# A change to a kernel

A Trainium2 kernel in raw Bass. Each change is traced through the code before it is run; then its result is given, and at the end why.

## The inputs

From the reference program:

~~~python
D_MODEL = 1024
BATCH = 1
SEQ = 512
DEPTH = 2
N_MIXERS = 2
N_RWKV_LAYERS = (DEPTH + N_MIXERS - 1) // N_MIXERS
N_DIFF_LAYERS = DEPTH // N_MIXERS
NORM_EPS = 1e-6
RW_HEAD = 64
RW_HEADS = D_MODEL // RW_HEAD
RW_WIDTH = RW_HEADS * RW_HEAD
RW_N_PROJ = 4
RW_N_MIX = 6
DECAY_LORA = max(32, int(round(1.8 * D_MODEL ** 0.5 / 32)) * 32)
ICLR_LORA = max(32, int(round(1.8 * D_MODEL ** 0.5 / 32)) * 32)
GN_EPS = 64e-5
DA_HEADS = 8
DA_QK_DIM = D_MODEL // DA_HEADS // 2
DA_V_DIM = 2 * DA_QK_DIM
DA_WIDTH = DA_HEADS * DA_V_DIM
DA_SUBLN_EPS = 1e-5
ROPE_THETA = 10000.0
Q_BLOCK = 128
PLE_DIM = 256
N_A_LAYERS = DEPTH // 2
N_B_LAYERS = DEPTH - N_A_LAYERS
CONV_WIDTH = 3
N_HEADS = 8
HEAD_DIM = 64
ATT_WIDTH = N_HEADS * HEAD_DIM
RMS_EPS = 1e-6
_drawn_inputs = setup_inputs
def setup_inputs(seed=0):
    out = dict(first_inputs(seed))
    for name, value in second_inputs(seed + 1).items():
        if name != "x":
            out[name + "_2"] = value
    return out
def setup_inputs(seed=0):
    import zlib
    import numpy as np
    out = dict(_drawn_inputs(seed))
    spreads = {}
    factors = {'rw_w1': 8.0,
     'rw_w2': 8.0,
     'rw_ln_b': 4.214,
     'da_lq1': 5.644,
     'da_lk1': 8.0,
     'da_lq2': 4.533,
     'da_lk2': 7.668,
     'pe_norm': 3.185,
     'norm_kv_2': 8.0,
     'norm_b_2': 7.831,
     'norm_f_2': 2.868}
    for name, (base, spread) in spreads.items():
        noise = np.random.default_rng([zlib.crc32(name.encode()), seed]).standard_normal(out[name].shape)
        drawn = base * np.exp(spread * noise) if base else spread * noise
        out[name] = __import__('jax').numpy.asarray(drawn.astype(out[name].dtype))
    for name, factor in factors.items():
        out[name] = (out[name] * factor).astype(out[name].dtype)
    return out
~~~

## The kernel

This version passes the check below. Parts that the changes do not touch are left out, as marked.

~~~python
import math
from contextlib import ExitStack
import numpy as np
import concourse.bass as bass
from concourse import mybir
P = 128
F32 = mybir.dt.float32
F32R = mybir.dt.float32r
ALU = mybir.AluOpType
ACT = mybir.ActivationFunctionType
AX = mybir.AxisListType
TOK = 512
DM = 1024
NT = DM // P
# ... lines 15 to 28 left out
(G_RW, MU_R, MU_K, MU_V, MU_G, MU_W, MU_A, W0, A0, K_K, K_A, R_K, LN_W, LN_B, G_DA,
# ... lines 30 to 81 left out
RUN_K, RUN_R, RUN_V, RUN_GATE = (2, 8), (10, 16), (18, 24), (26, 32)
# ... lines 83 to 100 left out
        self.eng, self.sem, self.n, self.trip = eng, sem, 0, None
# ... lines 102 to 122 left out
def emit(nc, ctx, a, out):
# ... lines 124 to 181 left out
    (MV,) = over(x_at, [("mix_v", [P, NT, TOK])])
# ... lines 183 to 226 left out
    def sem(name):
        if name not in made:
            made[name] = ctx.enter_context(nc.semaphore(name))
        return made[name]
# ... lines 231 to 243 left out
    def bonus_product(j):
        return (KEEP[:, :], MV[:, 5, :], MV[:, 6, :], MV[:, 7, :],
# ... lines 246 to 265 left out
    def low_ready(eng, count):
        first = RUN_R[0] + 2
# ... lines 268 to 281 left out
    def _(sp):
# ... lines 283 to 360 left out
        sp.wait_ge(sem("mix_done"), 4 * NT)
# ... lines 362 to 530 left out
    def _(pe):
# ... lines 532 to 597 left out
        for n in range(NT):
            if n >= 4:
                pe.wait_ge(sem("ple_kept"), n - 3)
            elif n < 2:
# ... lines 602 to 611 left out
        kept = (("ple_kept", 4), ("kk_squared", 0), ("r_kept", NT), ("v_kept", 2 * NT), ("gate_kept", 3 * NT))
        def rw_slot(s, middle=None):
            run, j = divmod(s, NT)
            low_ready(pe, RUN_K[0] + s + 1)
            name, first = kept[(s - 4) // NT + 1] if s >= 4 else kept[0]
            pe.wait_ge(sem(name), s - 3 - first if s >= 4 else first + s + 1)
            for k in range(NT):
                if j == 0:
                    pe.wait_ge(sem("act_ready"), A_K + NT * run + k + 1)
                last = split_product(BANK[s % 4], s % 2, lambda w, k=k: w[:, k, :], k, k == 0, k == NT - 1)
                if j == NT - 1 and k < NT - 1:
                    last.then_inc(sem("a_free"), 1)
                if k == 3 and middle is not None:
                    middle()
            last.then_inc(sem("mm_done"), 1)
        low, up = slice(0, CH), slice(CH, P)
        def lora_in(k):
            for n, (mix, rows_) in enumerate(((MIXW, low), (MIXA, up))):
                m = pe.matmul(BANK[6][rows_, :], LW1[:, n, k, :], mix[:, k, :], start=(k == 0), stop=(k == NT - 1),
                              skip_group_check=True)
            m.then_inc(sem("lora_mm"), 1)
        def lora_out(j):
            if j == 0:
                pe.wait_ge(sem("lora_act"), 2)
            else:
                pe.wait_ge(sem("sig_done"), 2 * j)
            for n, rows_ in enumerate((low, up)):
                m = pe.matmul(BANK[4 + n], LW2[rows_, j * P:(j + 1) * P], LT[rows_, :], start=True, stop=True)
            m.then_inc(sem("z_mm"), 1)
        def kk_sums(b):
            pe.wait_ge(sem("kk_squared"), 4 * b + 4)
            for j in range(4 * b, 4 * b + 4):
                m = head_sum(BANK[7], TMP[:, j % 4, :], j)
            m.then_inc(sem("kk_mm"), 1)
        pe.wait_ge(sem("tables_in"), 64)
        for j in range(NT):
            if j < 4:
                rw_slot(j)
            else:
                rw_slot(j, lambda j=j: lora_out(2 * (j - 4)))
            if j == 2:
                pe.wait_ge(sem("lora_in"), 64)
            if j in (2, 3):
                pe.wait_ge(sem("lora_mix"), 8 * (j - 1))
                for k in range(4 * (j - 2), 4 * (j - 1)):
                    lora_in(k)
            if j >= 4:
                lora_out(2 * (j - 4) + 1)
            if j == 0:
                for k in range(2):
                    turn_p(1, k, 4 + k)
            if j == 3:
                pe.wait_ge(sem("small_done"), 6)
            if j == 4:
                kk_sums(0)
        def kk_spread(j):
            if j == 0:
                pe.wait_ge(sem("kk_rstd"), 4)
            else:
                pe.wait_ge(sem("kk_unit"), j)
            head_spread(BANK[6], SPREADHR, RKC, j).then_inc(sem("kk_bcast"), 1)
        def block_a(j):
            pe.wait_ge(sem("el_done"), j + 1)
            if j:
                pe.wait_ge(sem("a_kept"), j)
            for m in range(TT):
                o = slice(m * CH, (m + 1) * CH)
                for q, rows_ in enumerate((low, up)):
                    for h, hp in enumerate((low, up)):
                        c = 2 * m + q
                        last = pe.matmul(BANK[4 + h][rows_, o], NKX[hp, 0, j, chunk(c)], KRX[hp, 0, j, chunk(c)],
                                         start=True, stop=True, skip_group_check=True)
            last.then_inc(sem("a_mm"), 1)
        def bonus_sums(b):
            pe.wait_ge(sem("bonus_mul"), 4 * b + 4)
            if b == 0:
                pe.wait_ge(sem("kk_rstd"), 1)
            for j in range(4 * b, 4 * b + 4):
                m = head_sum(BANK[7], bonus_product(j), j)
            m.then_inc(sem("bonus_mm"), 1)
# ... lines 692 to 705 stand in the diff
            if j >= 2:
                pe.wait_ge(sem("v_stacked"), 4 * (j - 1))
            turn_four(BANK[6 - 2 * (j % 2)], [TMP[:, j % 2, t * P:(t + 1) * P] for t in range(TT)]).then_inc(sem("v_turn_mm"), 1)
        def bonus_spread(j):
            if j == 0:
                pe.wait_ge(sem("bonus_kept"), 2)
            if j >= 2:
# ... lines 713 to 723 stand in the diff
                if j == 2:
                    pe.wait_ge(sem("a_kept"), NT)
                turn_v(j - 1)
                bonus_spread(j - 2)
        for j in range(NT):
            rw_slot(3 * NT + j)
            if j == 0:
                turn_v(NT - 1)
            if j < 2:
                bonus_spread(NT - 2 + j)
        XB, NKB, SB, YB = (BANK[0], BANK[1]), BANK[2], BANK[5], (BANK[6], BANK[7])
        WB, UB = (BANK[3], BANK[4]), (BANK[4], BANK[3])
        pe.wait_ge(sem("gate_kept"), NT - 2)
        pe.wait_ge(sem("v_stacked"), 4 * NT)
        pe.wait_ge(sem("bonus_v"), NT)
        def tile_cols(j):
            return slice(j * CH, (j + 1) * CH)
        def products(c, g):
            n = 2 * c + g
            xb = YB if n == 1 else XB
            if n > 1:
                pe.wait_ge(sem("x_kept"), 6 if n == 2 else 4 * n)
            for m4 in range(4):
                j, o = 4 * g + m4, slice(m4 * P, (m4 + 1) * P)
                kr = [KRX[hp, :, j, chunk(c)] for hp in (low, up)]
                for rows_, even, odd in ((low, 0, 1), (up, 1, 0)):
                    pe.matmul(xb[0][rows_, o], NKX[low, even, j, chunk(c)], kr[0], start=True, stop=True, skip_group_check=True)
                    m = pe.matmul(xb[1][rows_, o], NKX[up, odd, j, chunk(c)], kr[1], start=True, stop=True, skip_group_check=True)
            m.then_inc(sem("x_mm"), 1)
        def rows_of(c, g):
            pe.wait_ge(sem("nk_scaled"), c + 1)
            n = 2 * c + g
            if n:
                pe.wait_ge(sem("rows_kept"), 3 * n)
            turn_four(NKB, [NKP[:, 4 * g + m].rearrange("p n t -> p (n t)") for m in range(4)]).then_inc(sem("rows_mm"), 1)
        def w_of(c):
            pe.wait_ge(sem("x_kept"), 8 * c + 6 if c else 4)
            pe.wait_ge(sem("kt_placed"), 2 * (c + 1))
            pe.wait_ge(sem("v_placed"), 4 * c + 2)
            if c:
                pe.wait_ge(sem("state_done"), 2 * c)
            for j in range(NT):
                for h, hp in enumerate((low, up)):
                    m = pe.matmul(WB[h][hp, tile_cols(j)], XA[:, j, h, :], SVX[c % 2][:, j, h, :], start=(j == 0), stop=True,
                                  skip_group_check=True)
            m.then_inc(sem("w_mm"), 1)
        def first_corner(pair):
            pe.wait_ge(sem(f"blocks_in{pair // 2}"), 64 if pair == 0 else 128)
            pe.wait_ge(sem("turned_in"), 16 * 4 * (pair + 1))
            if pair:
                pe.wait_ge(sem("corner_kept"), 4 * pair)
                pe.wait_ge(sem("u_kept"), 4 * pair)
            for n in range(2):
                for j in range(NT):
                    for h in range(2):
                        o = (n * NT + j) * BL
                        m = pe.matmul(UB[h][block_rows(h, 1), o:o + BL], blocks_of(block_rows(h, 0), 2 * pair + n, slice(BL, CH))[:, j, :],
                                      TRT[block_rows(h, 0), n, j, :], start=(o == 0), stop=True, skip_group_check=True,
                                      tile_position=(h * CH, h * CH + BL))
            m.then_inc(sem("corner_mm"), 1)
        def second_corner(pair):
            pe.wait_ge(sem("corner_kept"), 4 * pair + 2)
            for n in range(2):
                for j in range(NT):
                    for h in range(2):
                        o = (n * NT + j) * BL
                        m = pe.matmul(UB[h][block_rows(h, 0), o:o + BL], TRT[block_rows(h, 1), n, j, :],
                                      blocks_of(block_rows(h, 1), 2 * pair + n, slice(BL, CH))[:, j, :], start=(o == 0), stop=True,
                                      skip_group_check=True, tile_position=(h * CH + BL, h * CH))
            m.then_inc(sem("corner_mm"), 1)
        def u_of(c):
            pe.wait_ge(sem("corner_kept"), 4 * (c // 2) + 4)
            pe.wait_ge(sem("w_kept"), 2 * c + 2)
            for j in range(NT):
                for h, hp in enumerate((low, up)):
                    m = pe.matmul(UB[h][hp, tile_cols(j)], blocks_of(hp, c, slice(0, CH))[:, j, :], WX[hp, j, :], start=(j == 0), stop=True,
                                  skip_group_check=True)
            m.then_inc(sem("u_mm"), 1)
        def s_of(c):
            pe.wait_ge(sem("rows_kept"), 6 * (c + 1))
# ... lines 804 to 1034 left out
        def sb_dense(first, last):
            for at in range(first, min(last, len(SB_SLOTS) * NT)):
# ... lines 1037 to 1041 left out
                if k == 0:
# ... lines 1043 to 1045 left out
                    elif i > 2:
# ... lines 1047 to 1144 left out
    def _(act):
# ... lines 1146 to 1185 left out
        def split_mix(run, k, src):
            n = run * NT + k
            if run:
                if k < NT - 1:
                    act.wait_ge(sem("a_free"), (run - 1) * (NT - 1) + k + 1)
                else:
                    act.wait_ge(sem("mm_done"), RUN_K[1] + run * NT)
            act.wait_ge(sem("mix_done"), n + 1)
            act.activation(AHI[:, k, :], src, ACT.Copy).then_inc(sem("hi_act"), 1)
# ... lines 1195 to 1202 left out
        def own_key(k):
            if k == 0:
                act.wait_ge(sem("small_done"), 2)
            elif k < 3:
# ... lines 1207 to 1217 left out
        split_mix(0, 0, key_mix(0))
        hi(1)
        own_key(2)
        for k, (first, own_next, slot, then) in enumerate((((0,), 3, 0, ()), ((1,), 4, 2, (2,)), ((), 5, 0, (3,)), ((), 6, 0, (4,)),
                                                           ((), 7, 0, (5,)), ((), 0, 3, (6,)), ((), 0, 0, (7,))), 1):
            split_mix(0, k, key_mix(k))
            for n in first:
                keep_ple(n)
            if own_next:
                own_key(own_next)
            if slot:
                hi(slot)
            for n in then:
                keep_ple(n)
        def keep_k(j):
            act.wait_ge(sem("mm_done"), RUN_K[1] + j + 1)
            act.activation(KRX[:, 0, j, :], BANK[j % 4], ACT.Copy)
            if j >= 4:
                act.wait_ge(sem("kk_mm"), 1)
            act.activation(TMP[:, j % 4, :], BANK[j % 4], ACT.Square, scale=prm(K_K, j)).then_inc(sem("kk_squared"), 1)
        def sigmoids(j):
            act.wait_ge(sem("z_mm"), j + 1)
            if j >= 2:
                act.wait_ge(sem("scan_done"), j - 1)
            act.activation(SIG[:, j % 2, :], BANK[4], ACT.Sigmoid, bias=prm(W0, j)).then_inc(sem("sig_done"), 1)
            act.activation(NKX[:, 0, j, :], BANK[5], ACT.Sigmoid, bias=prm(A0, j)).then_inc(sem("sig_done"), 1)
        for j in range(NT):
            if j == 1:
                split_p(2)
                split_p(3)
            if j == 4:
                act.wait_ge(sem("p_spilled"), 32)
            if j < 4:
                for k in (2 * j, 2 * j + 1):
                    own_part(MIXW[:, k, :], k, 1)
                    own_part(MIXA[:, k, :], k, 2)
            if j == 0:
                act.wait_ge(sem("tables_in"), 64)
                act.activation(SPREADHR[:, :, :], SPREADH[:, :, :], ACT.Copy)
            if j >= 4:
                if j == 4:
                    act.wait_ge(sem("lora_mm"), NT)
                    act.activation(LT[0:CH, :], BANK[6][0:CH, :], ACT.Tanh).then_inc(sem("lora_act"), 1)
                    act.activation(LT[CH:P, :], BANK[6][CH:P, :], ACT.Copy).then_inc(sem("lora_act"), 1)
                if j > 4:
                    sigmoids(2 * j - 9)
                if j < NT - 1:
                    sigmoids(2 * j - 8)
                else:
                    for k in range(3):
                        split_mix(1, k, NKX[:, 1, k, :])
                    sigmoids(2 * j - 8)
                    for k in range(3, NT - 1):
                        split_mix(1, k, NKX[:, 1, k, :])
            hi(RUN_K[0] + j + 2)
            keep_k(j)
        split_mix(1, NT - 1, NKX[:, 1, NT - 1, :])
        sigmoids(NT - 1)
        act.preload_act_table_set("natural_log_exp_and_others")
        act.wait_ge(sem("kk_rstd"), 1)
        own.step(act.activation(RK, RK, ACT.Ln))
        act.activation(RK, RK, ACT.Exp, scale=-0.5).then_inc(sem("kk_rstd"), 1)
        act.wait_ge(sem("kk_rstd"), 2)
        act.activation(RKS[:, :], RK, ACT.Identity, scale=SIGN).then_inc(sem("kk_rstd"), 1)
        def decays(j):
            act.wait_ge(sem("scan_done"), j + 1)
            if j >= 2:
                act.wait_ge(sem("r_kept"), j - 1)
                act.wait_ge(sem("el_done"), j - 1)
            else:
                act.wait_ge(sem("kk_mm"), 2)
            act.activation(TMP[:, j % 2, :], KRX[:, 1, j, :], ACT.Exp, scale=-DECAY).then_inc(sem("decays"), 1)
            act.activation(TMP[:, 2 + j % 2, :], KRX[:, 1, j, :], ACT.Exp, scale=DECAY).then_inc(sem("decays"), 1)
        def k_factor(j):
            if j:
                act.wait_ge(sem("el_done"), j)
            act.activation(RB[:, :], NKX[:, 0, j, :], ACT.Identity, bias=STAT_KA[:, j:j + 1], scale=prm(K_A, j)
                           ).then_inc(sem("k_factor"), 1)
        def keep_a(j):
            act.wait_ge(sem("a_mm"), j + 1)
            if j >= 2:
                act.wait_ge(sem(f"a_out{j % 2}"), 16 * 4 * (j // 2))
            act.activation(SQ[:, j % 2, :].rearrange("p (h e) -> p h e", h=2), PS[:, 4:6, 0:TT * CH], ACT.Copy
                           ).then_inc(sem("a_kept"), 1)
        decays(0)
        k_factor(0)
        decays(1)
        for j in range(NT):
# ... lines 1306 to 1313 stand in the diff
                for k in range(NT - 1):
                    split_mix(2, k, MV[:, k, :])
                k_factor(NT - 1)
        split_mix(2, NT - 1, MV[:, NT - 1, :])
        def keep_v(j):
            act.wait_ge(sem("mm_done"), RUN_V[1] + j + 1)
            if j < 2:
                act.wait_ge(sem("r_kept"), NT - 1 + j)
                act.wait_ge(sem("el_done"), NT - 1 + j)
            else:
                act.wait_ge(sem("v_turn_mm"), j - 1)
                act.wait_ge(sem("bonus_v"), j - 1)
            act.activation(TMP[:, j % 2, :], BANK[j % 4], ACT.Copy).then_inc(sem("v_kept"), 1)
        low, up = slice(0, CH), slice(CH, P)
        def stack_v(j):
            act.wait_ge(sem("v_turn_mm"), j + 1)
            src = BANK[6 - 2 * (j % 2)].rearrange("p (m h d) -> p m h d", h=2, d=CH)
            to = VS[:, :, j, :].rearrange("p (m q) d -> p q m d", q=2)
            for q, rows_ in enumerate((low, up)):
                for h, dst in enumerate((up, low)):
                    act.activation(to[dst, q], src[rows_, :, h, :], ACT.Copy).then_inc(sem("v_stacked"), 1)
        def bonus_out(j):
            act.wait_ge(sem("bonus_v"), j + 1)
            act.dma_start(D_BV[j], TMP[:, 2 + j % 2, :]).then_inc(sem(f"bv_out{j % 2}"), 16)
        def keep_gate(j):
            act.wait_ge(sem("mm_done"), RUN_GATE[1] + j + 1)
            act.activation(GT[:, j, :], BANK[j % 4], ACT.Silu).then_inc(sem("gate_kept"), 1)
# ... lines 1341 to 1349 stand in the diff
                stack_v(j - 2)
            if j >= 3:
                bonus_out(j - 3)
            if j == NT - 2:
                for k in range(NT - 1):
                    split_mix(3, k, H[:, k, 1:TOK + 1])
        split_mix(3, NT - 1, H[:, NT - 1, 1:TOK + 1])
        stack_v(NT - 2)
        bonus_out(NT - 3)
        for j in range(NT):
            if j < NT - 2:
                hi(RUN_GATE[0] + j + 2)
            keep_gate(j)
            if j == NT - 2:
                act.wait_ge(sem("first_out"), 32)
                for n in range(2):
                    for h in range(2):
                        act.dma_start(TRT[block_rows(h, 0), n], D_TT[n, :, h].rearrange("j k s -> k j s")
                                      ).then_inc(sem("turned_in"), 16)
            if j == 0:
                stack_v(NT - 1)
            if 1 <= j < 3:
                bonus_out(NT - 3 + j)
        act.wait_ge(sem("gate_kept"), NT)
        act.sem_inc(sem("bank_free"), RUN_RWO[1] - 2)
        act.preload_act_table_set("natural_log_exp_and_others")
        def keep(dst, src, done):
            act.activation(dst, src, ACT.Copy).then_inc(sem(done), 1)
        def keep_rows(c, g):
            n = 2 * c + g
            act.wait_ge(sem("rows_mm"), n + 1)
            if c >= 2:
                act.wait_ge(sem("s_mm"), c - 1)
            src = BANK[2].rearrange("p (j h d) -> p j h d", h=2, d=CH)
            dst = NKR[:, c % 2, 4 * g:4 * g + 4]
            keep(dst[:, :, 0, :], src[:, :, 0, :], "rows_kept")
            keep(dst[low, :, 1, :], src[up, :, 1, :], "rows_kept")
            keep(dst[up, :, 1, :], src[low, :, 1, :], "rows_kept")
        def keep_first_corner(pair, h):
            act.wait_ge(sem("corner_mm"), 2 * pair + 1)
            keep(TRT[block_rows(h, 1)].rearrange("p n j t -> p (n j t)"), BANK[4 - h][block_rows(h, 1)], "corner_kept")
        def keep_second_corner(pair, h):
            act.wait_ge(sem("corner_mm"), 2 * pair + 2)
            dst = TRI0[block_rows(h, 0)] if pair == 0 else TRI1[block_rows(h, 0), 2 * pair - 2:2 * pair]
            keep(dst[:, :, :, BL:CH], BANK[4 - h][block_rows(h, 0)].rearrange("p (n j t) -> p n j t", j=NT, t=BL), "corner_kept")
        def keep_y(c):
            act.wait_ge(sem("yx_mm"), c + 1)
            for h, done in enumerate(("y_even", "y_odd")):
                for par in range(2):
                    src = BANK[6 + h][(low, up)[(h + par) % 2]].rearrange("p (j e t) -> p e j t", e=2, t=CH)
                    keep(YT[(low, up)[h], par::2, c * CH:(c + 1) * CH], src[:, par], done)
        keep_rows(0, 0)
        keep_first_corner(0, 0)
        keep_rows(0, 1)
        for c in range(NC):
            act.wait_ge(sem("w_mm"), c + 1)
            keep(WX[low], BANK[3][low], "w_kept")
            if c == 0:
                keep_second_corner(0, 0)
            else:
                keep_y(c - 1)
            act.wait_ge(sem("u_mm"), c + 1)
            if c == 0:
                act.wait_ge(sem("v_placed"), 4)
            keep(UV[low, :, 0, :], BANK[4][low], "u_kept")
            pair = (c + 1) // 2 if c % 2 and c + 1 < NC else 0
            if c + 2 < NC:
                keep_rows(c + 1, 0)
            if pair:
                for h in range(2):
                    keep_first_corner(pair, h)
            if c + 2 < NC:
                keep_rows(c + 1, 1)
            if pair:
                for h in range(2):
                    keep_second_corner(pair, h)
            if c in (4, 6):
                hi(RUN_PLE[1][0] + (c - 4) // 2)
        keep_y(NC - 1)
        for j in range(NT):
            act.wait_ge(sem("gn_center"), j + 1)
            act.activation(GSQ[:, j, :], gn_bank(j), ACT.Square).then_inc(sem("gn_squared"), 1)
# ... lines 1432 to 1507 left out
        def keep_v(j):
            act.wait_ge(sem("v_mm"), j + 1)
            act.activation(DV[:, :, j * P:(j + 1) * P], BANK[5].rearrange("p (t d) -> p t d", t=TT), ACT.Copy
                           ).then_inc(sem("v_turned"), 1)
# ... lines 1512 to 1524 left out
        for tick in range(DA_STEPS + 4):
# ... lines 1526 to 1532 left out
            if q == 0 and p:
                keep_v(p - 1)
# ... lines 1535 to 1702 left out
    def _(dve):
# ... lines 1704 to 1708 left out
            dve.wait_ge(sem("x_turned"), j + 1)
            dve.tensor_copy(XT[:, j, :], BANK[j]).then_inc(sem("xt_done"), 1)
        def rows_rstd(n, cols):
            dve.wait_ge(sem("norm_stat"), n)
            dve.reciprocal(NST[:, 0:cols], NST[:, 0:cols]).then_inc(sem("norm_stat"), 1)
        for t in range(TT - 1):
            dve.wait_ge(sem(f"x_in{t}"), 16 if t else 32)
            m = stt(out=DX[:, 2 * t:2 * t + 2, :].rearrange("p k t -> p (k t)"), in0=XROWS[:, t, :], scalar=1.0,
                    in1=XROWS[:, t, :], op0=ALU.mult, op1=ALU.mult, accum_out=NST[:, t:t + 1])
        m.then_inc(sem("norm_mm"), 1)
        rows_rstd(1, TT)
        for j in DVE_TILES:
            keep_tile(j)
        dve.memset(H[:, :, 0:1], 0.0)
        dve.wait_ge(sem("rows_turned"), 1)
        own.step(dve.tensor_copy(PRM[:, 0:PARAM_ROWS], BANK[6][:, 0:PARAM_ROWS]))
        own.step(dve.memset(PRM[:, PARAM_ROWS:PARAM_ROWS + 1], 0.0))
        dve.sem_inc(sem("small_done"), 1)
        def chunks(x):
            return x.rearrange("p (c t) -> p c t", t=CH)
        def mixed(dst, mu, k):
            return stt(out=dst, in0=DX[:, k, :], scalar=prm(mu, k), in1=H[:, k, 1:TOK + 1], op0=ALU.mult, op1=ALU.add)
        def lo_mix(run, k, src):
            dve.wait_ge(sem("hi_act"), A_K + run * NT + k + 1)
            tt(ALO[:, k, :], src, AHI[:, k, :].bitcast(F32), ALU.subtract).then_inc(sem("act_ready"), 1)
        def normalized(j):
            dve.wait_ge(sem("xt_kept" if j in ACT_TILES else "xt_done"), (ACT_TILES if j in ACT_TILES else DVE_TILES).index(j) + 1)
            stt(out=H[:, j, 1:TOK + 1], in0=XT[:, j, :], scalar=prm(G_RW, j), in1=BANK[7], op0=ALU.mult, op1=ALU.mult
                ).then_inc(sem("h_done"), 1)
        def shifted_part(dst, mu, k, parts):
            dve.wait_ge(sem("own_part"), parts)
            return stt(out=dst, in0=H[:, k, 0:TOK], scalar=prm(mu, k), in1=dst, op0=ALU.mult, op1=ALU.add)
        def lo_p(t):
            dve.wait_ge(sem("p_hi"), t + 1)
            hi_, lo_ = (AHI2[:, 4 + t, :], ALO2[:, 4 + t, :]) if t < 2 else (P1S[:, 0, t - 2, :], P1S[:, 1, t - 2, :])
            tt(lo_, BANK[2 + t], hi_.bitcast(F32), ALU.subtract).then_inc(sem("small_done"), 1)
        def key_part(k):
            shifted_part(key_mix(k), MU_K, k, k + 1).then_inc(sem("mix_done"), 1)
        dve.wait_ge(sem("norm_spread"), 1)
        normalized(0)
        for n, g in enumerate((MU_K, MU_W, MU_A)):
            own.step(ts(MU_REST[:, n * NT:(n + 1) * NT], PRM[:, g * NT:(g + 1) * NT], -1.0, 1.0, ALU.mult, ALU.add))
        ts(STAT_KA, PRM[:, K_A * NT:(K_A + 1) * NT], -1.0, 1.0, ALU.mult, ALU.add).then_inc(sem("small_done"), 1)
        normalized(1)
        lo_p(0)
        lo_p(1)
        key_part(0)
        normalized(2)
        for k in range(1, NT):
            key_part(k)
            if k + 2 < NT:
                normalized(k + 2)
            lo_mix(0, k - 1, key_mix(k - 1))
        lo_mix(0, NT - 1, key_mix(NT - 1))
        for k in range(NT):
            shifted_part(MIXW[:, k, :], MU_W, k, NT + 2 * k + 1).then_inc(sem("lora_mix"), 1)
            shifted_part(MIXA[:, k, :], MU_A, k, NT + 2 * k + 2).then_inc(sem("lora_mix"), 1)
            if k == 2:
                lo_p(2)
                lo_p(3)
        for j in range(NT):
            own.step(tt(DX[:, j, :], H[:, j, 0:TOK], H[:, j, 1:TOK + 1], ALU.subtract))
        dve.wait_ge(sem("lora_mm"), NT)
        for k in range(NT):
            mixed(NKX[:, 1, k, :], MU_R, k).then_inc(sem("mix_done"), 1)
        dve.wait_ge(sem("tables_in"), 64)
        for n in range(4):
            dve.wait_ge(sem(f"ple_out{n}"), 32)
        def scan(j):
            dve.wait_ge(sem("sig_done"), 2 * j + 1)
            dve.tensor_tensor_scan(KRX[:, 1, j, :], KEEP[:, :], SIG[:, j % 2, :], 0.0, ALU.mult, ALU.add
                                   ).then_inc(sem("scan_done"), 1)
        for j in range(NT - 1):
            if j == NT - 2:
                for k in range(3):
                    lo_mix(1, k, NKX[:, 1, k, :])
            scan(j)
        for k in range(3, NT):
            lo_mix(1, k, NKX[:, 1, k, :])
        scan(NT - 1)
# ... lines 1789 to 1794 stand in the diff
        T1, T3 = ACC[:, :], RB[:, :]
        def elements(j):
            E, PI = TMP[:, j % 2, :], TMP[:, 2 + j % 2, :]
            K_, A_, KH_ = KRX[:, 0, j, :], NKX[:, 0, j, :], NKX[:, 1, j, :]
            dve.wait_ge(sem("kk_bcast"), j + 1)
            stt(out=T1, in0=K_, scalar=prm(K_K, j), in1=BANK[6], op0=ALU.mult, op1=ALU.mult
                ).then_inc(sem("kk_unit"), 1)
            dve.wait_ge(sem("decays"), 2 * j + 2)
            dve.tensor_copy(PC[:, :, j], chunks(E)[:, :, CH - 1])
            own.step(tt(KH_, K_, PI, ALU.mult))
            dve.wait_ge(sem("kk_unit"), j + 1)
            tt(chunks(K_)[:, :, 1:CH], chunks(T1)[:, :, 1:CH], chunks(E)[:, :, 0:CH - 1], ALU.mult)
            own.step(dve.tensor_copy(chunks(K_)[:, :, 0:1], chunks(T1)[:, :, 0:1]))
            dve.wait_ge(sem("k_factor"), j + 1)
            own.step(stt(out=T1, in0=T1, scalar=-1.0, in1=A_, op0=ALU.mult, op1=ALU.mult))
            tt(A_, T1, PI, ALU.mult)
            tt(KH_, KH_, T3, ALU.mult).then_inc(sem("el_done"), 1)
        def receptance(j):
            got(RUN_R[1] + j)
            dve.wait_ge(sem("decays"), 2 * j + 2)
            tt(KRX[:, 1, j, :], BANK[j % 4], TMP[:, j % 2, :], ALU.mult).then_inc(sem("r_kept"), 1)
        def bonus_mul(j):
            dve.wait_ge(sem("r_kept"), j + 1)
            dve.wait_ge(sem("el_done"), j + 1)
            stt(out=bonus_product(j), in0=KRX[:, 1, j, :], scalar=prm(R_K, j), in1=NKX[:, 1, j, :], op0=ALU.mult, op1=ALU.mult
                ).then_inc(sem("bonus_mul"), 1)
        def mix_v(j):
            mixed(MV[:, j, :], MU_V, j).then_inc(sem("mix_done"), 1)
        def mix_gate(j):
            own.step(mixed(H[:, j, 1:TOK + 1], MU_G, j))
            dve.sem_inc(sem("mix_done"), 1)
        def weight_low(slot):
# ... lines 1827 to 1850 stand in the diff
        bonus_mul(7)
        for j in range(4):
            mix_gate(j)
        dve.wait_ge(sem("bonus_kept"), 1)
        stt(out=RKC[:, :], in0=BANK[7], scalar=IS_LOW, in1=RKS[:, :].bitcast(F32), op0=ALU.mult, op1=ALU.add
            ).then_inc(sem("bonus_kept"), 1)
        for j in range(4, NT):
            mix_gate(j)
        def bonus(j):
            dve.wait_ge(sem("v_kept"), j + 1)
            dve.wait_ge(sem("bonus_bcast"), j + 1)
            if j >= 2:
                dve.wait_ge(sem(f"bv_out{j % 2}"), 16 * (j // 2))
            tt(TMP[:, 2 + j % 2, :], TMP[:, j % 2, :], BANK[5 + 2 * (j % 2)], ALU.mult).then_inc(sem("bonus_v"), 1)
        for j in range(2):
            bonus(j)
        dve.wait_ge(sem("prob_in"), 16)
        blk = PROB[:, :, 0:BL * CH].rearrange("p b (s t) -> p b s t", t=CH)
        OUTER = ACC[:, :].rearrange("p (b e) -> p b e", b=2)
        for n in range(1, BL - 1):
            w = BL - 1 - n
            outer = OUTER[:, :, 0:n * w].rearrange("p b (s t) -> p b s t", t=w)
            own.step(tt(outer, blk[:, :, 0:n, n:n + 1].to_broadcast([P, 2, n, w]),
                        blk[:, :, n:n + 1, n + 1:BL].to_broadcast([P, 2, n, w]), ALU.mult))
            own.step(tt(blk[:, :, 0:n, n + 1:BL], blk[:, :, 0:n, n + 1:BL], outer, ALU.add))
            if n == 5:
                bonus(2)
            if n in (8, 11):
                bonus(n // 3 + 1)
            if n == 12:
                for k in range(NT - 1):
                    lo_mix(3, k, H[:, k, 1:TOK + 1])
                bonus(5)
                lo_mix(3, NT - 1, H[:, NT - 1, 1:TOK + 1])
            if n in (17, 22):
                bonus(n // 5 + 3)
        flat = PROB[:, :, :].rearrange("p b e -> p (b e)")
        for w in (BL, 16, 8, 4, 2, 1):
            row_step = 2 * w * (CH + 1)
            corners = [flat[:, i * row_step + (w + s) * CH:i * row_step + (w + s) * CH + w] for i in range(1) for s in range(1)]
            below = bass.AP(corners[0].tensor, corners[0].offset, [corners[0].ap[0], [row_step, CH // (2 * w)], [CH, w], [1, w]])
            dve.memset(below, 0.0)
        diagonal = flat[:, 0:CH * CH:CH + 1]
        dve.memset(diagonal, 1.0).then_inc(sem("inverse_done"), 1)
        for par in range(2):
            dve.wait_ge(sem(f"bv_out{par}"), 16 * (NT // 2))
        dve.wait_ge(sem("v_turn_mm"), NT)
        dve.wait_ge(sem("bonus_bcast"), NT)
        dve.wait_ge(sem("inverse_done"), 1)
        low_ready(dve, RUN_GATE[0] + 5)
        dve.tensor_copy(TURNED[:, :].rearrange("p (k s) -> p k s", s=BL), blk[:, 0].rearrange("p s t -> p t s")[:, 0:BL, :]
                        ).then_inc(sem("inverse_done"), 1)
        dve.memset(SV0[:, :], 0.0).then_inc(sem("inverse_done"), 1)
        low, up = slice(0, CH), slice(CH, P)
        incl = cst("incl_s").unsqueeze(1).to_broadcast([P, 4, CH])
        strict = cst("strict_s").unsqueeze(1).to_broadcast([P, 4, CH])
        def products_of(c, g, h):
            return BANK[h + (6 if 2 * c + g == 1 else 0)].rearrange("p (j n t) -> p j n t", n=2, t=CH)
        def keep_strict(c, g):
            dve.wait_ge(sem("x_mm"), 2 * c + g + 1)
            for h, other in enumerate((up, low)):
                tt(XA[other, 4 * g:4 * g + 4, h, :], products_of(c, g, h)[other, :, 0, :], strict[other], ALU.mult
                   ).then_inc(sem("x_kept"), 1)
        def keep_incl(c, g):
            for h in range(2):
                tt(XR[:, c % 2, 4 * g:4 * g + 4, h, :], products_of(c, g, h)[:, :, 1, :], incl, ALU.mult).then_inc(sem("x_kept"), 1)
        def tiles(x):
            return x.rearrange("p (j t) -> p j t", t=CH)
        def next_state(c):
            dve.wait_ge(sem("s_mm"), c + 1)
            for h, hp in enumerate((low, up)):
                dst = SVX[(c + 1) % 2][hp, :, h, :]
                if c == 0:
                    dve.wait_ge(sem("prob_in"), 48)
                    dve.tensor_copy(dst, tiles(BANK[5][hp])).then_inc(sem("state_done"), 1)
                else:
                    dve.wait_ge(sem("state_scaled"), 2 * (c - 1) + h + 1)
                    tt(dst, tiles(BANK[5][hp]), SP[hp], ALU.add).then_inc(sem("state_done"), 1)
        def keep(dst, src, done):
            dve.tensor_copy(dst, src).then_inc(sem(done), 1)
# ... lines 1931 to 2239 left out
        def keep_slot(i):
# ... lines 2241 to 2246 left out
            elif kind == "v":
# ... lines 2248 to 2321 left out
        for j in range(NT):
# ... lines 2323 to 2326 left out
            elif j < NT - 1:
# ... lines 2328 to 2351 left out
~~~

## The check

Each version is built for the chip and then run in the instruction-level simulator with its race detector on. The run must end, and the outputs must be finite and agree with the reference within bounds. A version can fail by a data race, a semaphore race, a deadlock, NaN or inf, wrong values, a read of memory that it has not written, or a refusal by the build. The simulator fills memory that was never written with NaN and refuses most reads of bytes that still belong to an earlier tile.

## Change 1, to the kernel above

~~~diff
--- before.py
+++ after.py
@@ -692,14 +692,15 @@
         for j in range(NT):
             if j == 0:
                 rw_slot(NT, lambda: kk_sums(1))
-                kk_spread(0)
+            elif j == 1:
+                rw_slot(NT + 1, lambda: kk_spread(0))
             else:
-                rw_slot(NT + j, (lambda: kk_spread(NT - 1)) if j == NT - 1 else None)
-            if j < NT - 2:
-                kk_spread(j + 1)
-            if 1 <= j < NT - 1:
-                block_a(j - 1)
-                if j == 4:
+                rw_slot(NT + j)
+            if j:
+                kk_spread(j)
+            if j >= 2:
+                block_a(j - 2)
+                if j == 5:
                     bonus_sums(0)
         def turn_v(j):
             pe.wait_ge(sem("v_kept"), j + 1)
@@ -713,11 +714,10 @@
                 pe.wait_ge(sem("bonus_v"), j - 1)
             head_spread(BANK[5 + 2 * (j % 2)], SPREADHR, RKC, j).then_inc(sem("bonus_bcast"), 1)
         for j in range(NT):
-            rw_slot(2 * NT + j)
-            if j < 2:
-                block_a(NT - 2 + j)
+            rw_slot(2 * NT + j, (lambda: bonus_sums(1)) if j == 2 else None)
+            if j in (1, 2):
+                block_a(NT - 3 + j)
             if j == 1:
-                bonus_sums(1)
                 pe.wait_ge(sem("kk_unit"), NT)
                 turn_v(0)
             if j >= 2:
@@ -1306,8 +1306,8 @@
             hi(RUN_R[0] + j + 2)
             if j < NT - 2:
                 k_factor(j + 1)
-            if 1 <= j < NT - 1:
-                keep_a(j - 1)
+            if j >= 2:
+                keep_a(j - 2)
             if j + 2 < NT:
                 decays(j + 2)
             if j == NT - 2:
@@ -1341,9 +1341,9 @@
         for j in range(NT):
             hi(RUN_V[0] + j + 2)
             keep_v(j)
-            if j < 2:
-                keep_a(NT - 2 + j)
-            if j == 1:
+            if j in (1, 2):
+                keep_a(NT - 3 + j)
+            if j == 2:
                 act.wait_ge(sem("bonus_mm"), 2)
                 act.activation(RKS[:, :], BANK[7], ACT.Identity, scale=SIGN).then_inc(sem("bonus_kept"), 1)
             if j >= 2:
@@ -1789,6 +1789,9 @@
         dve.wait_ge(sem("scan_done"), NT)
         dve.wait_ge(sem("kk_mm"), 2)
         ts(RK, BANK[7], 1e-24, None, ALU.max).then_inc(sem("kk_rstd"), 1)
+        dve.wait_ge(sem("z_mm"), NT)
+        for j in range(3):
+            mixed(MV[:, j, :], MU_V, j).then_inc(sem("mix_done"), 1)
         dve.wait_ge(sem("kk_rstd"), 3)
         stt(out=RKC[:, :], in0=RK, scalar=IS_LOW, in1=RKS[:, :].bitcast(F32), op0=ALU.mult, op1=ALU.add
             ).then_inc(sem("kk_rstd"), 1)
@@ -1827,24 +1830,23 @@
             u = slot % 4
             dve.wait_ge(sem("hi_done"), slot + 1)
             tt(WLO[:, u % 2], WRAW[:, u], WHI[:, u % 2].bitcast(F32), ALU.subtract).then_inc(sem("lo_vector"), 1)
-        dve.wait_ge(sem("z_mm"), NT)
         for j in range(NT - 2):
             elements(j)
+            weight_low(RUN_R[0] + j + 2)
+            receptance(j)
             if j == 5:
                 dve.wait_ge(sem("bonus_mm"), 1)
+            bonus_mul(j)
+            if 3 <= j < 5:
+                mix_v(j)
+        for j in range(5, NT):
             mix_v(j)
-            receptance(j)
-            bonus_mul(j)
-            weight_low(RUN_R[0] + j + 2)
-        mix_v(6)
-        mix_v(7)
         receptance(6)
         weight_low(RUN_V[0])
+        for k in range(NT):
+            lo_mix(2, k, MV[:, k, :])
         elements(6)
-        for k in range(NT - 1):
-            lo_mix(2, k, MV[:, k, :])
         receptance(7)
-        lo_mix(2, NT - 1, MV[:, NT - 1, :])
         weight_low(RUN_V[0] + 1)
         elements(7)
         bonus_mul(6)
~~~

### Trace

1. The hunks in order.
 - PE, R run: `kk_spread(0)` (BANK[6]) moves into the middle of slot NT+1. The other spreads move one slot later, `block_a` (BANK[4], BANK[5]) lags by two, and `bonus_sums(0)` (BANK[7]) moves to j = 5.
 - PE, V run: `bonus_sums(1)` goes inside slot 2*NT+2, and `block_a(6)`, `block_a(7)` come at j = 1, 2.
 - ACT, R run: `keep_a(j - 2)` replaces `keep_a(j - 1)` (SQ, `a_kept`).
 - ACT, V run: `keep_a(6)`, `keep_a(7)` come at j = 1, 2, and the `bonus_mm` wait with its RKS write at j = 2.
 - DVE, before `kk_rstd` 3: the `z_mm` wait and three `mixed(MV[:, j, :], ...)` move here (`mix_done`).
 - DVE, main loop: `weight_low` goes ahead of `receptance`, and `mix_v(3)`, `mix_v(4)` stay inside. `mix_v(5..7)` follow the loop, and all eight `lo_mix(2, k)` now precede `elements(6)`.

2. PE, R run, first trips. j = 0 runs slot 8 with `kk_sums(1)` in the middle. j = 1 runs slot 9 with `kk_spread(0)` in the middle, waiting `kk_rstd` 4. Can that count arrive? DVE gives 1, ACT gives 2 and 3 (Exp, then RKS), and DVE gives 4 with RKC. DVE needs `kk_mm` 2 from slot 8's middle and `z_mm` 8 from `lora_out(7)`, both earlier on PE. Slot 9's own start waits `kk_squared` 6 and weight slot 11, which lies below `first = RUN_R[0] + 2`; the supplier of that low half is not printed. Nothing printed makes a cycle here.

3. PE, middle and last trips. j = 4 runs slot 12, whose `kept` entry gives `r_kept` 1, supplied by `receptance(0)`. That needs `kk_bcast` 1 through `elements(0)`, now given in slot 9. `kk_spread(4)` waits `kk_unit` 4 from `elements(3)`, the previous reader of BANK[6]. `block_a(2)` waits `el_done` 3 and `a_kept` 2; ACT gives the second by `keep_a(1)` in its trip 3. j = 7 runs slot 15, then `kk_spread(7)` (`kk_unit` 7) and `block_a(5)`. So `kk_unit` 7, made inside `elements(6)`, is needed only after slot 15 has been issued.

4. Bonus products. `bonus_sums(0)` at j = 5 follows slot 13 and waits `bonus_mul` 4. DVE reaches `bonus_mul(3)` in trip 3, before its `bonus_mm` 1 wait in trip 5. The printed products in MV[:, 5..7] are not overwritten early: `mix_v(5)`, `mix_v(6)` and `mix_v(7)` follow that wait. The early writes touch only MV[:, 0..2]. Which tensors share `x_at` is left out; the same `z_mm` NT wait precedes the writes, but the waits inside `elements(0)` no longer do, so the sharing cannot be fully closed from the printed lines.

5. `weight_low(12 + j)` before `receptance(j)`. Formerly `got(RUN_R[1] + j)` ensured that slot 8 + j had finished reading the WLO half of that parity. Does anything else order the overwrite? `dve.wait_ge(sem("hi_done"), slot + 1)` follows ACT's write of the WHI half with the same parity, which the same products read. That write needs its own wait on PE, but the body of `hi` is left out. This stays an unprinted dependence rather than a demonstrated race.

6. Counts of `mix_done`. The K and R runs give 16, and the V writes are still issued as 0,1,2 | 3,4 | 5,6,7, so `split_mix(2, k)` waiting `mix_done` 17 + k names the correct tile. No value is skipped.

7. ACT around trip 6. The order is `hi(18)`, no `k_factor` since 6 < 6 is false, `keep_a(4)`, no `decays`, `split_mix(2, 0..6)`, then `k_factor(NT - 1)`. Only after trip 7, outside the loop, comes `split_mix(2, NT - 1, MV[:, NT - 1, :])`. `keep_a(4)` waits `a_mm` 5; PE's `block_a(4)` at j = 6 needs `el_done` 5 and `a_kept` 4, both available. The seven splits wait `a_free` 8 to 14 from slot 15, whose DVE inputs are `weight_low(17)` in trip 5 and `r_kept` 4. ACT therefore can reach `k_factor(7)`.

8. What does `k_factor(7)` need? Its line is `act.wait_ge(sem("el_done"), j)`, so `el_done` 7. Each `elements` gives one increment, on its last instruction: `tt(KH_, KH_, T3, ALU.mult).then_inc(sem("el_done"), 1)`. After the DVE loop over j = 0..5 the value is 6. The seventh can come only from `elements(6)`.

9. DVE after its loop. `mix_v(5..7)` raise `mix_done` to 24. `receptance(6)` waits for slot 14 and `decays` 14, the latter from ACT trip 4. `weight_low(18)` waits `hi_done` 19, from ACT trip 6. Then come `lo_mix(2, k)` for k = 0..7. For k = 0..6 the line `dve.wait_ge(sem("hi_act"), A_K + run * NT + k + 1)` asks for A_K + 17 to A_K + 23, supplied by the seven splits in ACT trip 6. For k = 7 it asks for A_K + 24.

10. Who supplies A_K + 24? Each `split_mix` gives one `hi_act`: the K run through A_K + 8, the R run through A_K + 16, and the V run's first seven through A_K + 23. The next is `split_mix(2, NT - 1, ...)`, issued by ACT after `k_factor(7)`. Could ACT pass that wait and issue the later activation? The wait stands earlier in the same ACT stream, and the Trainium skill's PSUM page describes ScalarE's queue as strict FIFO. The split stays behind it.

11. The cycle: DVE's `lo_mix(2, 7)` waits for ACT's `split_mix(2, 7)`, which is behind `k_factor(7)`; `k_factor(7)` waits for `el_done` 7; that belongs to `elements(6)`, now behind `lo_mix(2, 7)` on DVE. The old order had `elements(6)` before any `lo_mix(2, k)`, and `lo_mix(2, 7)` last, after `receptance(7)`. Both removed placements kept the circle open.

12. Remaining places. On PE, slot 15 can complete, but `kk_spread(7)` waits `kk_unit` 7 inside `elements(6)` and blocks too. ACT's V-run trip 2 waits `bonus_mm` 2 from slot 18's middle, and PE's `block_a(7)` comes after that slot; `keep_a(7)` then precedes the bonus wait. That order has no cycle, but the run does not get that far. The new operands keep existing forms and SBUF or PSUM placement, so no new operand rule arises.

13. Weighing: the unprinted `hi` wait and the `x_at` sharing leave possible races earlier in time, but neither is shown by a printed line. The cycle in step 11 depends on two in-order instruction streams and exact counts, hence on every schedule. The forecast is a hang at the end of the R run, with DVE held at `hi_act` A_K + 24 and ACT at `el_done` 7.

Verdict before the run: it deadlocks (chance of passing: 2 in 100).

### Result

The version deadlocked.

~~~text
DeadlockException: Deadlock detected!
simulate(): machine quiescent with 20 timeline(s) still parked — deadlock:
  core 0 I-10547: parked on SemWait { wait: SyncWait { sync_type: semaphore, id: 233, ant_name: Some("hi_act"), wait_mode: sem_ge_imm, wait_value: Some(24), wait_reg: None }, receive_overhead_ns: 7 }
  core 0 I-1867: parked on SemWait { wait: SyncWait { sync_type: semaphore, id: 174, ant_name: Some("kk_unit"), wait_mode: sem_ge_imm, wait_value: Some(7), wait_reg: None }, receive_overhead_ns: 29 }
  core 0 I-257: parked on SemWait { wait: SyncWait { sync_type: semaphore, id: 126, ant_name: Some("a_kept"), wait_mode: sem_ge_imm, wait_value: Some(6), wait_reg: None }, receive_overhead_ns: 0 }
  core 0 I-8488: parked on SemWait { wait: SyncWait { sync_type: semaphore, id: 175, ant_name: Some("el_done"), wait_mode: sem_ge_imm, wait_value: Some(7), wait_reg: None }, receive_overhead_ns: 8 }
  core 0 I-889: parked on SemWait { wait: SyncWait { sync_type: semaphore, id: 150, ant_name: Some("hi_done"), wait_mode: sem_ge_imm, wait_value: Some(21), wait_reg: None }, receive_overhead_ns: 35 }
[cut]
~~~

## Trying a fix

Step 11 found it: DVE parks at `hi_act` 24 (`lo_mix(2, 7)`), ACT at `el_done` 7, PE at `kk_unit` 7. Tile 7 must follow `elements(6)`. The same slip in ACT's V run: `keep_v(2)` needs `bonus_v` 1, behind the later `a_kept` 8 and `bonus_kept` 1; `keep_v` moves last.

~~~diff
--- before.py
+++ after.py
@@ -1341,5 +1341,4 @@
         for j in range(NT):
             hi(RUN_V[0] + j + 2)
-            keep_v(j)
             if j in (1, 2):
                 keep_a(NT - 3 + j)
@@ -1347,4 +1346,5 @@
                 act.wait_ge(sem("bonus_mm"), 2)
                 act.activation(RKS[:, :], BANK[7], ACT.Identity, scale=SIGN).then_inc(sem("bonus_kept"), 1)
+            keep_v(j)
             if j >= 2:
                 stack_v(j - 2)
@@ -1844,8 +1844,9 @@
         receptance(6)
         weight_low(RUN_V[0])
-        for k in range(NT):
+        for k in range(NT - 1):
             lo_mix(2, k, MV[:, k, :])
         elements(6)
         receptance(7)
+        lo_mix(2, NT - 1, MV[:, NT - 1, :])
         weight_low(RUN_V[0] + 1)
         elements(7)
~~~

`elements(6)` now waits only for supplied counts, so `k_factor(7)` and the last split can follow. In V-run trip 2, `keep_a(7)` and the RKS write need only slot 18 and `block_a(7)`, both free of `keep_v(2)`; then `bonus_spread(0)` can lead to `bonus_v` 1. All counts stay. The left-out SP order, the body of `hi` and the `x_at` sharing may still hide a deadlock or race, but a pass is likelier. Chance of passing: 77 in 100.

The patched version passed the check.

The pass bears out the two order changes together; no run tested the ACT hunk alone, and the patched version was not run on a chip. It cures the fault, giving up `lo_mix(2, 7)` ahead of `elements(6)`; `keep_v(1)` now follows `keep_a(6)` needlessly. "need only slot 18 and `block_a(7)`" is false: `keep_a(7)` also waits `a_out1` 192. "`keep_v` moves last" is false too: it moves behind the `j == 2` block, and `stack_v(j - 2)` still follows it in the trip. Issuing the eighth split before `k_factor(NT - 1)` would also open the first circle.

## Why change 1 failed

The old code was protected because `elements(6)` preceded all the V-run `lo_mix` calls, and in the V run `keep_a(7)` and the RKS write stood in trip 1, ahead of `keep_v(2)`. The deciding rule is the code's wait counts, plus in-order issue; the PSUM page calls the ScalarE and VectorE queues strict FIFO. An increment behind a wait that depends on it never comes, which holds for both circles. A chip running these instructions would hang too (not run).

The trace in hindsight. The forecast was right. Steps 8 to 11 decided it, with the exact counts.

Step 12 is false where it says "That order has no cycle". In the failing version `keep_v(2)` stands before the `j == 2` block and waits `bonus_v` 1. That needs `bonus_spread(0)`, which waits `bonus_kept` 2; DVE gives it only after `bonus_kept` 1, which ACT issues in that block. This second deadlock was never reached (not run). The patched version moves the block ahead of `keep_v(j)`.

Step 1 is loose where it says that the other spreads move one slot later: `kk_spread(7)` only moves from the middle of slot 15 to its end, as step 3 places it.

Steps 4 and 5 rested on left-out lines. The patched version keeps both orders and passed, so the simulator raised no objection to either; that says nothing about a chip.

To carry over. When work is moved across engines' streams, write each stream's order and follow every moved wait to its increment, looking for a return to something behind the wait. After finding one cycle, trace the other moved blocks the same way, including waits inside helpers such as `keep_v`.
